# A change to a kernel

A Trainium2 kernel in raw Bass. Each change is traced through the code before it is run; then its result is given, and at the end why.

## The inputs

From the reference program:

~~~python
D_MODEL = 1024
BATCH = 1
SEQ = 512
DEPTH = 1
ATT_HEADS = 8
ATT_HEAD_DIM = 64
IDX_HEADS = 8
IDX_HEAD_DIM = 64
TOPK_MAX = 256
Q_BLOCK = 128
RET_HEADS = 4
RET_HEAD_DIM = 128
RET_CHUNK = 128
ROPE_THETA = 10000.0
ATT_WIDTH = ATT_HEADS * ATT_HEAD_DIM
RET_WIDTH = RET_HEADS * RET_HEAD_DIM
MIX_WIDTH = ATT_WIDTH + RET_WIDTH
IN_SPLITS = (ATT_WIDTH, ATT_WIDTH, ATT_WIDTH, IDX_HEADS * IDX_HEAD_DIM, IDX_HEAD_DIM, IDX_HEADS,
             RET_WIDTH, RET_WIDTH, RET_WIDTH, RET_WIDTH)
IN_WIDTH = sum(IN_SPLITS)
N_GROUPS = 4
EXPERTS_PER_GROUP = 8
N_EXPERTS = N_GROUPS * EXPERTS_PER_GROUP
EXPERT_TOPK = 2
D_EXPERT = 256
N_MOD = 6
EPS = 1e-6
kernel_name = 'hybrid_dsa_retention_hmoe_block'
_drawn_inputs = setup_inputs
def setup_inputs(seed: int = 0) -> dict:
    key = jax.random.key(seed)
    ks = jax.random.split(key, 20)
    f32 = jnp.float32
    nrm = lambda k, shape, s: jax.random.normal(k, shape, f32) * s
    L = DEPTH
    x = jax.random.normal(ks[0], (BATCH, SEQ, D_MODEL), f32)
    c = jax.random.normal(ks[1], (BATCH, D_MODEL), f32)
    positions = (jax.random.randint(ks[2], (BATCH, 1), 0, 1024) + jnp.arange(SEQ)[None, :]).astype(jnp.int32)
    return {
        'x': x,
        'c': c,
        'positions': positions,
        'g_pre_mix': 1.0 + nrm(ks[3], (L, D_MODEL), 0.05),
        'w_ada': nrm(ks[4], (L, D_MODEL, N_MOD * D_MODEL), 0.5 * D_MODEL ** -0.5),
        'b_ada': nrm(ks[5], (L, N_MOD * D_MODEL), 0.02),
        'w_in': nrm(ks[6], (L, D_MODEL, IN_WIDTH), D_MODEL ** -0.5),
        'w_out': nrm(ks[7], (L, MIX_WIDTH, D_MODEL), MIX_WIDTH ** -0.5),
        'g_post_mix': 1.0 + nrm(ks[8], (L, D_MODEL), 0.05),
        'g_pre_ffn': 1.0 + nrm(ks[9], (L, D_MODEL), 0.05),
        'w_group': nrm(ks[10], (L, D_MODEL, N_GROUPS), D_MODEL ** -0.5),
        'b_group': nrm(ks[11], (L, N_GROUPS), 0.01),
        'w_expert': nrm(ks[12], (L, D_MODEL, N_EXPERTS), D_MODEL ** -0.5),
        'b_expert': nrm(ks[13], (L, N_EXPERTS), 0.01),
        'w_gate_exp': nrm(ks[14], (L, N_EXPERTS, D_MODEL, D_EXPERT), D_MODEL ** -0.5),
        'w_up_exp': nrm(ks[15], (L, N_EXPERTS, D_MODEL, D_EXPERT), D_MODEL ** -0.5),
        'w_down_exp': nrm(ks[16], (L, N_EXPERTS, D_EXPERT, D_MODEL), D_EXPERT ** -0.5),
        'g_post_ffn': 1.0 + nrm(ks[17], (L, D_MODEL), 0.05),
    }
def setup_inputs(seed=0):
    import zlib
    import numpy as np
    out = dict(_drawn_inputs(seed))
    spreads = {}
    factors = {'b_group': 3.057, 'b_expert': 2.802, 'g_post_ffn': 3.832}
    for name, (base, spread) in spreads.items():
        noise = np.random.default_rng([zlib.crc32(name.encode()), seed]).standard_normal(out[name].shape)
        drawn = base * np.exp(spread * noise) if base else spread * noise
        out[name] = __import__('jax').numpy.asarray(drawn.astype(out[name].dtype))
    for name, factor in factors.items():
        out[name] = (out[name] * factor).astype(out[name].dtype)
    return out
~~~

## The kernel

This version passes the check below. Parts that the changes do not touch are left out, as marked.

~~~python
from contextlib import ExitStack
import math
import numpy as np
import concourse.bass as bass
from concourse import mybir
P = 128
D = 1024
S = 512
NB = S // P
KD = D // P
HEADS, DH = 8, 64
RHEADS, RDH = 4, 128
# ... lines 13 to 22 left out
MAGIC = 1.5 * 2.0 ** 23
TWO_PI = (6.28125, 0.0019350051879882812, 3.019916050268e-07)
HALF = P // 2
# ... lines 26 to 47 left out
GU_LANDED = {p: sum(64 if q in SOON else 32 for q in ORDER[:POS[p] + 1] if GU_SLOT[q] == GU_SLOT[p]) for p in ORDER}
# ... lines 49 to 52 left out
NOBODY = 8 * S
# ... lines 54 to 64 left out
I32 = mybir.dt.int32
U32 = mybir.dt.uint32
COL = {"qa": 0, "ka": 512, "va": 1024, "qi": 1536, "kw": 2048, "qr": 2120, "kr": 2632, "vr": 3144, "gr": 3656}
KW = DH + HEADS
KINDS = ["qi", "kw", "ka", "qa", "va", "qr", "kr", "vr", "gr"]
TURNED = ("qi", "kw", "ka", "qa", "qr", "kr")
def last_block(kind):
    return 0 if kind == "kw" else NB - 1
PROJECTED = [(kind, b) for kind in KINDS for b in range(last_block(kind) + 1)]
ITEMS = ([("ada", 0), ("ada", 1), ("ada", 2), ("ada", 3), ("in", "qi"), ("in", "kw"), ("ada", 4), ("in", "ka"),
          ("ada", 5), ("in", "qa"), ("ada", 6), ("in", "va"), ("ada", 7), ("in", "qr"), ("ada", 8), ("in", "kr"),
# ... lines 76 to 78 left out
ADA_BESIDE = {kind: 4 + i for i, kind in enumerate(k for k in KINDS if k != "kw")}
C_ID, C_CAUSAL, C_LT, C_ONES, C_TRIG, C_IOTA = 0, 128, 256, 384, 512, 516
# ... lines 81 to 85 left out
C_ZERO = C_EPS + 1
NCONST = C_ZERO + 1
def shape_constants():
    c = np.zeros((P, NCONST), np.float32)
    i = np.arange(P)
    c[:, C_ID:C_ID + P] = np.eye(P)
    c[:, C_CAUSAL:C_CAUSAL + P] = np.where(i[None, :] <= i[:, None], 0.0, NEG)
    c[:, C_LT:C_LT + P] = i[:, None] < i[None, :]
# ... lines 94 to 100 stand in the diff
    part, far, a, s = i // HALF, i // 32 % 2, i // 4 % 8, i % 4
    c[:, C_ROW:C_ROW + P] = 2 * (32 * far + 8 * s + a) + part + 1
    c[:, C_EPS] = EPS
    g = 1.0 - 2.0 ** (-5.0 - np.arange(RHEADS))
    diff = np.arange(S)[None, None, :] - i[:, None, None]
    decay = np.where(diff >= 0, np.exp(np.log(g)[None, :, None] * np.maximum(diff, 0)), 0.0) * RDH ** -0.5
    pair = (np.arange(NB)[None, :, None] * P + i[:, None, None]) * 2 + np.arange(2)[None, None, :]
    c[:, C_PAIR:C_PAIR + 2 * NB] = pair.reshape(P, 2 * NB) - NOBODY
    e = np.arange(NE)
    c[:, C_KEY:C_KEY + NE] = NE - 1 - e + np.where(e < FIXED, 2.0 * NE * S * (FIXED - e), 0.0)
    return c, decay.reshape(P, RHEADS * S).astype(np.float32)
IHEADS = [(b, h) for b in range(1, NB) for h in range(HEADS)]
AHEADS = [(b, h) for b in range(NB) for h in range(HEADS)]
class Plan:
    def __init__(self):
        self.bank, self.before, last = {}, {}, {}
        self.tp, self.sc, self.rope, self.unit, self.scores = {}, {}, {}, {}, 0
        self.v = {}
        def use(name, bank, width=1):
            self.bank[name] = bank
            self.before[name] = [last[b] for b in range(bank, bank + width) if b in last]
            for b in range(bank, bank + width):
# ... lines 123 to 139 left out
        idx_from, att_from, ret_from = units.index(("ka", 1)), units.index(("va", 0)), units.index(("gr", 0))
        for n, (s, b) in enumerate(units):
            name = ("unit", s, b)
            if (s, b) == ("ka", 0):
                use(("kwback",), 7)
            self.unit[name] = n
            use(name, n % 2)
            step(*name)
            if s in TURNED:
                self.rope[name] = len(self.rope)
# ... lines 150 to 199 left out
        use(("table",), 7)
# ... lines 201 to 208 left out
def build(nc, t, out):
    plan = Plan()
    steps = plan.steps
    with ExitStack() as ctx:
        def sb(name, words, dt=F32, parts=P):
            return ctx.enter_context(nc.sbuf_tensor(name, [parts, words], dt))
        def sem(name):
            return ctx.enter_context(nc.semaphore(name))
# ... lines 217 to 219 left out
        xs = sb("xs", NB * D)
        hT = sb("hT", KD * S)
        work = sb("work", 4 * 2048 + 512)
        both_bufs = sb("both_bufs", 2048 + 2560)
        ropebuf, retbuf = both_bufs[:, 0:2048], both_bufs[:, 2048:4608]
        rows = sb("rows", 4 * D)
        accB, G1, S2, T2 = (rows[:, i * D:(i + 1) * D] for i in range(4))
        score = sb("score", P * (2 + 3 + 4))
        cst = sb("cst", NCONST)
# ... lines 229 to 234 left out
        ctl = sb("ctl", NOV + 1 + NE, I32)
        gix = sb("gix", 1, U32)
        six = sb("six", 1, U32)
        x3 = xs[:, :].rearrange("p (b d) -> p b d", b=NB)
        hT3 = hT[:, :].rearrange("p (k t) -> p k t", k=KD)
        ident = cst[:, C_ID:C_ID + P]
        ones = cst[:, C_ONES:C_ONES + P]
        qaT = work[:, 0:2048].rearrange("p (c t) -> p c t", c=4)
        kaT = work[:, 2048:4096].rearrange("p (c t) -> p c t", c=4)
        va = work[:, 4096:6144].rearrange("p (b e) -> p b e", b=NB)
        qiT = work[:, 6144:8192].rearrange("p (c t) -> p c t", c=4)
# ... lines 246 to 256 stand in the diff
        mixA = work[:, 6144:8192].rearrange("p (c t) -> p c t", c=4)
        Rsb = work[:, 0:2048].rearrange("p (b e) -> p b e", b=NB)
        def tail(s):
# ... lines 260 to 264 left out
        into.update(qr=qrT, kr=krT)
# ... lines 266 to 268 left out
        def gate_and_up(s):
            if s < RING:
                return ring[:, s * SLOT:s * SLOT + 2 * KD * F]
            return (rows[:, :], both_bufs[:, 0:2 * KD * F], xs[:, 0:2 * KD * F])[s - RING]
# ... lines 273 to 277 left out
        def cols(at, n):
            return sm[:, at:at + n]
# ... lines 280 to 296 left out
        cst_in, c_in, pre_in, post_in = sem("cst_in"), sem("c_in"), sem("pre_in"), sem("post_in")
# ... lines 298 to 303 left out
        x_evA, x_evV, root_set = sem("x_evA"), sem("x_evV"), sem("root_set")
        x_ss, x_r, x_n = sem("x_ss"), sem("x_r"), sem("x_n")
        wout_done = sem("wout_done")
# ... lines 307 to 314 stand in the diff
        relu_ready, relu_used = sem("relu_ready"), sem("relu_used")
        mod_done, mod_ready = sem("mod_done"), sem("mod_ready")
        it_ready, kw_out = sem("it_ready"), sem("kw_out")
# ... lines 318 to 359 left out
        h2_dram = nc.dram_tensor("h2_rows", [S, D], F32, kind="Internal").ap()
        st_dram = nc.dram_tensor("norm_rows", [2, D], F32, kind="Internal").ap()
        y_dram = nc.dram_tensor("pair_rows", [2 * S, D], F32, kind="Internal").ap()
# ... lines 363 to 373 left out
        def prow(ap, n):
            return ap.broadcast_to([P, n])
        block = ctx.enter_context(nc.Block())
        def bank(use):
            return ps[plan.bank[use]]
        def read_out(use):
# ... lines 380 to 384 left out
            if use == ("kwback",):
                return rope_ab, plan.rope[("unit", "ka", 0)] + 1
            if use in plan.rope:
                return rope_ab, plan.rope[use] + 1
            if use in plan.v:
                return v_ready, plan.v[use] + 1
            if kind == "unit":
# ... lines 392 to 400 left out
                    "rank": lambda: (early_ready, 1),
                    "wout": lambda: (mix_n, use[1] + 1)}[kind]()
# ... lines 403 to 408 stand in the diff
            if kind == "ada":
                return ada_done, what + 1
            if kind == "in":
                return unit_done, plan.unit[("unit", what, last_block(what))] + 1
            return wout_done, NB
        def rotated(kind):
            return roped, plan.rope[("unit", kind, last_block(kind))] + 1
# ... lines 416 to 423 stand in the diff
            return evac, plan.tp[use] + 1 - KD
        XG = [work[:, (4 + i) * D:(5 + i) * D] for i in range(GATHERS)]
        XT = [hT[:, (2 + i) * KD * P:(3 + i) * KD * P].rearrange("p (k c) -> p k c", k=KD) for i in range(2)]
# ... lines 427 to 431 left out
        YG = [room[:, i * 2 * D:(i + 1) * 2 * D].rearrange("p (j d) -> p j d", j=2)
              for room in (rows, both_bufs) for i in range(2)]
        BLANK = score[:, 0:D]
        SEL = [score[:, i * S:(i + 1) * S] for i in range(DIRECT)]
        SUM_BANK, SUMMED = (2, 4, 0, 6), 2
# ... lines 437 to 443 left out
        def load_half(sp, e, s, part, signal):
            w = KD * F // 2
            at = gate_and_up(s)
            for m, weights in enumerate((wg_d, wu_d)):
                sp.dma_start(at[:, (2 * m + part) * w:(2 * m + part + 1) * w],
                             pick(weights, e)[:, part * w:(part + 1) * w]).then_inc(signal, 16)
        def load_down(sp, e, s, signal):
            sp.dma_start(down_rows(s), pick(wd_d, e)).then_inc(signal, 16)
        def load_down_half(sp, e, s, part, signal):
            c = slice(part * D, (part + 1) * D)
# ... lines 454 to 459 left out
        def iT(h, j):
            at = (0, 512, 896, 1152)[j] + (h % 2) * 1280
            return retbuf[:, at:at + S - j * P]
        zero = cst[:, C_ZERO:C_ZERO + 1]
        eps = cst[:, C_EPS:C_EPS + 1]
# ... lines 465 to 472 left out
        SMX = [xs[:, i * 512:(i + 1) * 512] for i in range(2)]
        PEX = [xs[:, 1024 + i * 512:1536 + i * 512] for i in range(2)]
# ... lines 475 to 485 left out
        def rt(at, n):
            return score[:, at:at + NB * n].rearrange("p (b n) -> p b n", b=NB)
        def spare(at, n):
            return retbuf[:, 2048 + at:2048 + at + n]
        LG, GMAX, GSUBV, GEXV, GSUM, GTOP = rt(0, 36), rt(144, 1), rt(152, NG), rt(168, NG), rt(184, 1), rt(188, 1)
# ... lines 491 to 512 left out
        RANK_AT, EARLY_AT = (spare(at, NB * NEARLY).rearrange("p (b n) -> p b n", b=NB) for at in (320, 336))
# ... lines 514 to 518 left out
        def _(sp):
            sp.dma_start(cst[:, :], t["cst"]).then_inc(cst_in, 16)
            for n, (kind, what) in enumerate(ITEMS):
# ... lines 522 to 530 left out
                elif kind == "in":
                    width = KW if what == "kw" else 512
                    sp.dma_start(chunk(n, width), w_in[:, :, COL[what]:COL[what] + width]).then_inc(landed[s], 16)
                else:
                    sp.dma_start(chunk(n), w_out[:, :, what * 512:(what + 1) * 512]).then_inc(landed[s], 16)
# ... lines 536 to 542 stand in the diff
            sp.dma_start(w_router[:, :, NG:NG + NE], w_exp).then_inc(router_in, 16)
            for e in (0, 3):
                sp.wait_ge(*used_up(LAST_IN[e]))
# ... lines 546 to 556 left out
            sp.wait_ge(unit_done, len(plan.unit))
# ... lines 558 to 590 left out
            for part in range(2):
                sp.wait_ge(gu_mm if part else gu_half, 1)
                for place in SOON:
                    load_half(sp, name(place), GU_SLOT[place], part, gu_in[GU_SLOT[place]])
# ... lines 595 to 601 left out
            for part in range(2):
# ... lines 603 to 619 left out
            rows = y_dram.rearrange("(b p j) d -> b p j d", b=NB, j=2)
            for b in range(NB):
                sp.dma_start(YG[b], rows[b]).then_inc(y_back[b], 16)
            sp.wait_ge(gu_mm, NS)
            sp.dma_start(x3[:, NB - 1, :], out_blocks[NB - 1]).then_inc(x_in, 16)
            for part, c in enumerate(HALVES):
                sp.wait_ge(o_add, part + 1)
# ... lines 627 to 632 left out
        def _(pe):
            def chunk_unit(name, b):
# ... lines 635 to 639 left out
                at = tokens(name)
# ... lines 641 to 653 left out
                mm.then_inc(unit_done, 1)
            def turn_weights_back():
                o = take(pe, ("kwback",))
                pe.wait_ge(kw_out, 1)
# ... lines 658 to 661 left out
            def sum_mod(i):
                m, half = i // 2, i % 2
# ... lines 664 to 684 left out
            for b in range(NB):
                if b == NB - 2:
                    sum_mod(RING - 1)
                pe.wait_ge(x_n, b + 1)
# ... lines 689 to 702 left out
            def idx(b, h):
# ... lines 704 to 706 left out
                pe.wait_ge(*rotated("kw"))
                pe.matmul(o[:, 0:n], qiT[lo:lo + DH, h // 2, b * P:(b + 1) * P], kiT[lo:lo + DH, 0:n],
                          start=True, stop=True).then_inc(sc_done, 1)
            def ret_scores(h):
                if h == 0:
                    pe.wait_ge(*rotated("kr"))
# ... lines 713 to 877 left out
            def gate_up(u):
# ... lines 879 to 885 left out
                for k in range(KD):
# ... lines 887 to 893 left out
                    for h, place in enumerate(UNITS[u]):
                        rows = slice(h * n, (h + 1) * n)
# ... lines 896 to 906 left out
            def end_last(u):
# ... lines 908 to 912 left out
                def down_half(i):
# ... lines 914 to 919 left out
                    for n in range(2):
                        o = ps[Y_BANK[(2 * u + n) % 3]]
                        for h, place in enumerate(UNITS[u]):
                            rows = slice(h * r, (h + 1) * r)
# ... lines 924 to 936 left out
            def down(u):
# ... lines 938 to 941 left out
                for n in range(2):
# ... lines 943 to 946 left out
                    for i in range(KF):
                        for h, place in enumerate(UNITS[u]):
                            rows = slice(h * r, (h + 1) * r)
# ... lines 950 to 962 left out
            def overflow(o):
                pe.wait_ge(ov_x, o * 16 + 16)
                rows = XG[0].rearrange("p (q k) -> p k q", k=KD)
                for k in range(KD):
                    mm = pe.transpose(ps[2 + k // 4][:, (k % 4) * P:(k % 4 + 1) * P], rows[:, k, :], ident)
# ... lines 968 to 1014 left out
                collect(NS, b)
        @block.scalar
# ... lines 1017 to 1029 stand in the diff
            for b in range(NB):
                a.activation(xn[:, b, :], x3[:, b, :], ACT.Square, accum_out=ss1[:, b:b + 1]).then_inc(x_ss, 1)
            act.wait_ge(x_ss, NB)
            a.activation(r1, ss1, ACT.Sqrt, bias=eps, scale=1.0 / D).then_inc(rooted, 1)
            act.wait_ge(x_r, 1)
            for b in range(NB):
                a.activation(xn[:, b, :], x3[:, b, :], ACT.Identity, bias=zero, scale=ss1[:, b:b + 1]).then_inc(x_n, 1)
            def bring(use, dst):
                act.wait_ge(tp_done, plan.tp[use] + 1)
                n = dst.shape[1] if len(dst.shape) == 2 else dst.shape[1] * dst.shape[2]
                src = bank(use)[:, 0:n]
                if len(dst.shape) == 3:
                    src = src.rearrange("p (c t) -> p c t", c=dst.shape[1])
                a.activation(dst, src, ACT.Copy).then_inc(evac, 1)
            act.wait_ge(gs_ready, 2)
            for k in range(0, KD, 2):
# ... lines 1046 to 1056 stand in the diff
            act.dma_start(rb[:, NG:NG + NE], prow(t["b_expert"], NE)).then_inc(post_in, 16)
# ... lines 1058 to 1083 stand in the diff
                    act.wait_ge(sc_done, plan.sc[s] + 1)
                    if i >= 2:
                        act.wait_ge(relu_used, i - 1)
                    a.activation(RELU[i % 2][:, 0:n], bank(s)[:, 0:n], ACT.Relu).then_inc(relu_ready, 1)
                elif s[0] == "att":
# ... lines 1089 to 1094 left out
                    a.activation(PEX[u % 2][:, 0:n], SMX[u % 2][:, 0:n], ACT.Exp, bias=nmx[:, u % 2:u % 2 + 1],
                                 scale=-1.0, accum_out=rsum[:, b, h:h + 1]).then_inc(att_exp, 1)
                elif s[0] == "pt":
# ... lines 1098 to 1101 left out
                elif s[0] == "even":
                    for u in (s[1], s[1] + 1):
                        n = (AHEADS[u][0] + 1) * P
                        act.wait_ge(att_inv, u // 2 + 1)
                        a.activation(PEX[u % 2][:, 0:n], PEX[u % 2][:, 0:n], ACT.Identity, bias=zero,
                                     scale=rinv[:, u % 2:u % 2 + 1]).then_inc(att_even, 1)
                elif s[0] == "pv" and AHEADS[s[1]][1] == HEADS - 2:
                    b = AHEADS[s[1]][0]
                    act.wait_ge(o_done, s[1] + 2)
                    a.activation(mixA[:, :, b * P:(b + 1) * P],
                                 bank(("atto", b))[:, :].rearrange("p (c t) -> p c t", c=4), ACT.Copy).then_inc(att_ready, 1)
                elif s[0] == "reto":
                    h = s[1]
                    if h == 0:
                        act.wait_ge(sc_done, plan.sc[("att", NH - 1)] + 1)
                        act.dma_start(G2, prow(t["g_post_ffn"], D)).then_inc(post_in, 16)
                    act.wait_ge(o_done, NH + h + 1)
                    a.activation(Rsb[:, :, h * RDH:(h + 1) * RDH],
                                 bank(s)[:, :].rearrange("p (b e) -> p b e", b=NB), ACT.Copy).then_inc(R_ready, 1)
                elif s[0] == "RETN":
                    act.wait_ge(unit_done, len(plan.unit))
                    act.wait_ge(ret_ss, RHEADS)
                    a.activation(rr, ssr, ACT.Sqrt, bias=eps, scale=1.0 / RDH).then_inc(ret_sq, 1)
                    for b in range(NB):
                        bring(("rett", b), hT3[:, 4:8, b * P:(b + 1) * P])
                elif s[0] == "OUT":
                    for b in range(NB + 1):
                        if b < NB:
                            w = plan.bank[("wout", b)] * 512
# ... lines 1131 to 1133 left out
                            a.activation(rm[:, b:b + 1], ssm[:, b:b + 1], ACT.Sqrt, bias=eps,
                                         scale=1.0 / D).then_inc(rooted, 1)
# ... lines 1136 to 1140 left out
                        if b < NB:
# ... lines 1142 to 1144 left out
                            a.activation(r2[:, b:b + 1], ss2[:, b:b + 1], ACT.Sqrt, bias=eps,
                                         scale=1.0 / D).then_inc(res_sq, 1)
# ... lines 1147 to 1150 left out
            def turned(u):
                if u >= 2:
                    act.wait_ge(gu_mm, u - 1)
                for q in range(2):
                    act.wait_ge(xt_mm, 2 * u + 1 + q)
                    a.activation(XT[u % 2][:, 4 * q:4 * q + 4, :],
                                 ps[XT_BANK[q]][:, :].rearrange("p (k c) -> p k c", k=4), ACT.Copy).then_inc(xt_ev, 1)
            def gated(u):
# ... lines 1159 to 1161 left out
                a.activation(EG[u % 2], ps[GU_BANK[u % 2]][:, 0:F], ACT.Exp, scale=-1.0).then_inc(gu_exp, 1)
            def hid_turned(u):
# ... lines 1164 to 1166 left out
                a.activation(HT[u % 2].rearrange("p i c -> p (i c)"), ps[HT_BANK][:, 0:KF * P],
                             ACT.Copy).then_inc(ht_ev, 1)
            def downed(u):
# ... lines 1170 to 1174 left out
                a.activation(YO[u % 2][:, 0:512], ps[Y_BANK[(2 * u) % 3]][:, :], ACT.Identity, bias=zero,
                             scale=row_wt[:, u:u + 1]).then_inc(y_evA, 1)
# ... lines 1177 to 1180 left out
            def overflow(o):
                act.wait_ge(ov_turned, o + 1)
                for q in range(2):
                    ins = a.activation(XT[0][:, 4 * q:4 * q + 4, :],
                                       ps[2 + q][:, :].rearrange("p (k c) -> p k c", k=4), ACT.Copy)
                ins.then_inc(ov_brought, 1)
                act.wait_ge(ov_gu, o + 1)
                a.activation(EG[1], ps[4][:, 0:F], ACT.Exp, scale=-1.0).then_inc(ov_exp, 1)
                act.wait_ge(ov_ht, o + 1)
                a.activation(HT[0].rearrange("p i c -> p (i c)"), ps[HT_BANK][:, 0:KF * P], ACT.Copy).then_inc(ov_htev, 1)
                act.wait_ge(ov_y, o + 1)
                act.wait_ge(ov_ix, o * 3 + 3)
                a.activation(YO[0][:, 0:512], ps[6][:, :], ACT.Identity, bias=zero, scale=over_wt).then_inc(ov_evA, 1)
# ... lines 1194 to 1206 left out
            for i in range(KF):
                act.wait_ge(ht_mm, NU + i)
                a.activation(HT[(NU - 1) % 2][:, i, :], ps[HT_BANK][:, i * P:(i + 1) * P], ACT.Copy).then_inc(ht_ev, 1)
            downed(NU - 1)
            a.activation(yr, eps.to_broadcast([P, NB]), ACT.Sqrt, bias=eps).then_inc(root_set, 1)
            act.wait_ge(root_set, 2)
            for b in range(NB):
# ... lines 1214 to 1216 left out
                a.activation(yr[:, b:b + 1], yss[:, b:b + 1], ACT.Sqrt, bias=eps, scale=1.0 / D).then_inc(y_sq, 1)
                if b == NB - 2:
                    act.wait_ge(y_inv, b + 1)
                    a.activation(YG[b][:, 1, :], YG[b][:, 1, :], ACT.Identity, bias=zero,
                                 scale=yss[:, b:b + 1]).then_inc(y_scaled, 1)
        @block.vector
        def _(dve):
            v = nc.vector
            chained = [0]
            def link(ins):
                chained[0] += 1
                ins.then_inc(v_chain, 1)
                dve.wait_ge(v_chain, chained[0])
            def relay(ins, s, n):
                ins.then_inc(s, 1)
                dve.wait_ge(s, n)
            dve.wait_ge(cst_in, 16)
            dve.wait_ge(c_in, 16)
# ... lines 1235 to 1238 left out
            def ada(i, piece, pieces):
                m, half = i // 2, i % 2
                acc = (accA[:, m, :] if m < 2 else accB)[:, half * 512:(half + 1) * 512]
                w = chunk(AT[("ada", i)])
                if m < 2:
                    if pieces == 4 and piece == 0:
                        dve.wait_ge(quarter_in, 16)
                    else:
                        dve.wait_ge((half_in, landed)[2 * piece // pieces][AT[("ada", i)]], 16)
                elif piece == 0:
                    land(dve, AT[("ada", i)])
                if piece == 0:
                    if m >= 2 and half == 0:
                        dve.wait_ge(bias_in, 16 * (m - 1))
                for k in range(piece * KD // pieces, (piece + 1) * KD // pieces):
                    if m < 2 and k == 0:
                        ins = v.tensor_scalar(acc, w[:, 0, :], sc_[:, 0:1], None, ALU.mult)
                    else:
                        ins = v.scalar_tensor_tensor(out=acc, in0=w[:, k, :], scalar=sc_[:, k:k + 1], in1=acc,
                                                     op0=ALU.mult, op1=ALU.add)
                    if k < KD - 1:
# ... lines 1260 to 1278 stand in the diff
                    if (i, piece) == (RING - 1, 2):
                        dve.wait_ge(rooted, 1)
                        v.reciprocal(ss1, r1).then_inc(x_r, 1)
                    ada(i, piece, pieces)
            dve.wait_ge(pre_in, 32)
            dve.wait_ge(modA_done, 2)
            o = bank(("modA",))
            v.tensor_tensor(sh1, o[:, 0:KD], cb[:, 0:KD], ALU.add).then_inc(gs_ready, 1)
            link(v.tensor_tensor(modA_s[:, 0:KD], o[:, KD:2 * KD], cb[:, KD:2 * KD], ALU.add))
            relay(v.scalar_tensor_tensor(out=gs1, in0=modA_s[:, 0:KD], scalar=1.0, in1=cg, op0=ALU.add,
                                         op1=ALU.mult), gs_ready, 2)
            for k in range(1, KD, 2):
# ... lines 1291 to 1297 stand in the diff
                table = 1 if kind in ("qr", "kr") else 0
                rows = slice(0, DH if kind == "kw" else P)
# ... lines 1300 to 1318 stand in the diff
            def topk():
                for b in range(1, NB):
                    m = mask_of(b)
# ... lines 1322 to 1344 left out
            def logits(b):
                dve.wait_ge(router_done, b + 1)
                o = bank(("router", b))
                if b == 0:
                    link(v.tensor_tensor(rb[:, :], o[:, 36:72], rb[:, :], ALU.add))
                ins = v.scalar_tensor_tensor(out=LG[:, b, :], in0=o[:, 0:36], scalar=ss2[:, b:b + 1],
                                             in1=rb[:, :], op0=ALU.mult, op1=ALU.add)
                relay(ins, lg_ready, b + 1)
            def routing():
                def numbers(n):
                    return cst[:, C_IOTA:C_IOTA + n].unsqueeze(1).to_broadcast([P, NB, n])
# ... lines 1356 to 1361 left out
                v.tensor_tensor(GSUBV, LG[:, :, 0:NG], GMAX.to_broadcast([P, NB, NG]), ALU.subtract).then_inc(g_sub, 1)
# ... lines 1363 to 1377 left out
                v.tensor_tensor(DSUB, BEST[:, :, 1:2], BEST[:, :, 0:1], ALU.subtract).then_inc(d_sub, 1)
# ... lines 1379 to 1417 left out
                for n in range(2):
                    c = slice(n * 512, (n + 1) * 512)
                    v.tensor_tensor(G2[:, c], bank(("MOD", 5, n))[:, :], G2[:, c], ALU.mult).then_inc(mod_ready, 1)
# ... lines 1421 to 1486 left out
                v.tensor_tensor(IN_ROW, in_pairs(ROW, P),
                                cst[:, C_ROW:C_ROW + P].unsqueeze(1).to_broadcast([P, 2 * NB, P]), ALU.is_equal)
                v.tensor_tensor(IN_WT, IN_TILE, in_pairs(wts, NT), ALU.mult)
                v.tensor_tensor(IN_TILE, IN_TILE, cst[:, C_PAIR:C_PAIR + 2 * NB].unsqueeze(2).to_broadcast(
                    [P, 2 * NB, NT]), ALU.mult).then_inc(slot_ready, 1)
                link(v.tensor_tensor(OVC, BINC.unsqueeze(1).to_broadcast([P, NOV, NE]),
                                cst[:, C_IOTA:C_IOTA + NOV].unsqueeze(2).to_broadcast([P, NOV, NE]), ALU.is_le))
# ... lines 1494 to 1498 left out
                v.tensor_copy(row_wt, bank(("table",))[:, NT:2 * NT]).then_inc(wt_ready, 1)
                link(v.tensor_scalar(pid_t[:, FIRST_UNITS:NT], bank(("table",))[:, FIRST_UNITS:NT], float(NOBODY), None,
# ... lines 1501 to 1504 left out
            for s in steps:
                if s in plan.rope:
                    rotate(s)
                elif s in plan.v:
                    pass
                elif s[0] == "unit":
                    pass
                elif s[0] == "gate":
# ... lines 1513 to 1516 left out
                    relay(v.tensor_tensor(gr[:, b, :], bank(("unit", "gr", b))[:, :], gr[:, b, :], ALU.mult), g_ready,
                          b + 1)
                elif s[0] == "idx":
# ... lines 1520 to 1529 left out
                    if h == HEADS - 1:
                        link(v.tensor_tensor(m[:, b * P:n], m[:, b * P:n], cst[:, C_CAUSAL:C_CAUSAL + P], ALU.add))
                elif s[0] == "att":
# ... lines 1533 to 1536 left out
                    if u == 0:
                        dve.wait_ge(x_n, NB)
                    if u >= 2:
                        dve.wait_ge(att_exp, u - 1)
                    v.tensor_tensor_reduce(SMX[u % 2][:, 0:n], bank(s)[:, 0:n], mask_of(b),
                                           -ATT_SCALE, 3.0e38, ALU.add, ALU.min,
                                           nmx[:, u % 2:u % 2 + 1]).then_inc(att_max, 1)
                elif s[0] == "even":
                    b, h = AHEADS[s[1]]
                    dve.wait_ge(att_exp, s[1] + 2)
                    if s[1] >= 2:
                        dve.wait_ge(att_even, s[1])
# ... lines 1549 to 1555 stand in the diff
                elif s[0] == "ret":
                    h = s[1]
                    if h == 0:
# ... lines 1559 to 1563 left out
                    for j in range(NB):
                        n = S - j * P
                        dve.wait_ge(sc_done, plan.sc[("ret", h, j)] + 1)
                        v.tensor_tensor(iT(h, j), bank(("ret", h, j))[:, 0:n], decay[:, h, 0:n],
                                        ALU.mult).then_inc(it_ready, 1)
                elif s[0] == "reto":
                    h = s[1]
                    if h == 0:
                        dve.wait_ge(roped, len(plan.rope))
                    dve.wait_ge(R_ready, h + 1)
                    R = Rsb[:, :, h * RDH:(h + 1) * RDH]
                    sq = ropebuf[:, 0:NB * RDH].rearrange("p (b e) -> p b e", b=NB)
                    link(v.tensor_tensor(sq, R, R, ALU.mult))
                    relay(v.tensor_reduce(ssr[:, h * NB:(h + 1) * NB], sq, AX, ALU.add), ret_ss, h + 1)
                    if h == 2:
                        for g in range(3):
                            Rg = Rsb[:, 0:NB - 1, g * RDH:(g + 1) * RDH]
                            ins = v.tensor_tensor(Rg, Rg, gr[:, 0:NB - 1, g * RDH:(g + 1) * RDH], ALU.mult)
                        link(ins)
                    elif h == 3:
# ... lines 1584 to 1586 left out
                elif s[0] == "RETN":
# ... lines 1588 to 1594 left out
                elif s[0] == "MOD":
# ... lines 1596 to 1601 left out
                    for n in range(2):
                        c = slice(n * 512, (n + 1) * 512)
                        o = bank(("MOD", m, n))
                        if m == 2:
                            ins = v.tensor_tensor(G1[:, c], o, G1[:, c], ALU.mult)
                        elif m == 3:
                            ins = v.tensor_copy(T2[:, c], o)
                        elif m == 4:
                            ins = v.scalar_tensor_tensor(out=S2[:, c], in0=o, scalar=1.0, in1=S2[:, c], op0=ALU.add,
                                                         op1=ALU.mult)
                        ins.then_inc(mod_ready, 1)
                elif s[0] == "OUT":
                    shift_router()
                    for b in range(NB):
# ... lines 1616 to 1635 left out
                        v.tensor_tensor(H2[b % 2], H2[b % 2], T2, ALU.add).then_inc(h2_ready, 1)
# ... lines 1637 to 1669 left out
            def select():
                dve.wait_ge(blank_out, 16 * DIRECT)
                link(v.tensor_copy(tok_f, tok_t[:, NS:NU]))
                for i in range(DIRECT):
                    for b in range(NB):
                        ins = v.tensor_scalar(SEL[i][:, b * P:(b + 1) * P], cst[:, C_IOTA:C_IOTA + P], float(b * P),
                                              tok_f[:, i:i + 1], ALU.add, ALU.is_equal)
                ins.then_inc(sel_ready, 1)
# ... lines 1678 to 1705 left out
            def combine(b):
                y = YG[b]
                dve.wait_ge(sel_done, b + 1)
                at = SUM_BANK[b] * 512
                relay(v.tensor_tensor(y[:, 0, :], y[:, 0, :], psum[:, at:at + D], ALU.add), y_sum, b + 1)
# ... lines 1711 to 1716 left out
            def scale(b):
# ... lines 1718 to 1725 left out
            scale(0)
# ... lines 1727 to 1729 left out
            scale(1)
# ... lines 1731 to 1740 left out
        def _(pool):
            g = nc.gpsimd
            def rotate(s):
# ... lines 1744 to 1752 stand in the diff
            g.memset(accB, 0.0).then_inc(accB_clear, 1)
            bias(2)
            for s in steps:
                if s in plan.rope:
                    rotate(s)
                if s[0] == "MOD" and s[1] < 5:
                    bias(s[1] + 1)
            pool.wait_ge(mod_ready, 6)
            pool.dma_start(st_dram[0:1, :], S2[0:1, :]).then_inc(st_out, 16)
            pool.dma_start(st_dram[1:2, :], T2[0:1, :]).then_inc(st_out, 16)
# ... lines 1763 to 1770 left out
            token_bound, pair_bound = g.to_reg(S - 1), g.to_reg(2 * S - 1)
# ... lines 1772 to 1832 left out
def kernel(**inputs):
# ... lines 1834 to 1836 left out
    cst, decay = shape_constants()
    given = {name: np.ascontiguousarray(inputs[name]) for name in INPUTS}
    given.update(cst=cst, decay=decay)
# ... lines 1840 to 1847 left out
~~~

## The check

Each version is built for the chip and then run in the instruction-level simulator with its race detector on. The run must end, and the outputs must be finite and agree with the reference within bounds. A version can fail by a data race, a semaphore race, a deadlock, NaN or inf, wrong values, a read of memory that it has not written, or a refusal by the build. The simulator fills memory that was never written with NaN and refuses most reads of bytes that still belong to an earlier tile.

## Change 1, to the kernel above

~~~diff
--- before.py
+++ after.py
@@ -94,7 +94,7 @@
     c[:, C_ONES:C_ONES + P] = 1.0
     for n, half in enumerate((DH // 2, RDH // 2)):
         c[:, C_TRIG + 2 * n] = np.float32(10000.0) ** (-(i % half).astype(np.float32) / np.float32(half))
-        c[:, C_TRIG + 2 * n + 1] = np.where(i // half % 2 == 0, 1.0, -1.0)
+        c[:, C_TRIG + 2 * n + 1] = np.where(i // half % 2 == 0, -1.0, 1.0)
     c[:, C_IOTA:C_IOTA + P + 1] = np.arange(P + 1)
     p = np.arange(NEARLY)
     c[:, C_FIX:C_FIX + NEARLY] = P * (p // 2) + p % 2 + 1
@@ -246,11 +246,10 @@
         kiT = work[:, 8192:8704]
         head_wts = retbuf[DH:KW, 0:S]
         into = {"qi": qiT, "ka": kaT, "qa": qaT}
-        trig = xs[:, 2048:4096].rearrange("p (n f t) -> p n f t", n=2, f=2)
-        posi = ropebuf[:, 0:S].bitcast(I32)
-        posf, turns = xs[:, 0:S], xs[:, S:2 * S]
-        CROSS = [ropebuf[:, i * S:(i + 1) * S] for i in range(2)]
+        trig = [home.rearrange("p (f t) -> p f t", f=2) for home in (ropebuf[:, 0:2 * S], xs[:, 2048:2048 + 2 * S])]
         SWAPPED = [ropebuf[:, (2 + i) * S:(3 + i) * S] for i in range(2)]
+        posi = SWAPPED[0].bitcast(I32)
+        posf, turns = T2[:, 0:S], T2[:, S:2 * S]
         decay = xs[:, 2048:4096].rearrange("p (h t) -> p h t", h=RHEADS)
         xn = work[:, 0:4096].rearrange("p (b d) -> p b d", b=NB)
         accA = work[:, 4096:6144].rearrange("p (m n) -> p m n", m=2)
@@ -307,8 +306,7 @@
         ang_ready, trig_ready = sem("ang_ready"), sem("trig_ready")
         modA_done, gs_ready = sem("modA_done"), sem("gs_ready")
         unit_done, tp_done, sc_done, o_done = sem("unit_done"), sem("tp_done"), sem("sc_done"), sem("o_done")
-        rope_ab, roped, swapped, pos_in = (sem("rope_ab"), sem("roped"), [sem("swapped0"), sem("swapped1")],
-                                                       sem("pos_in"))
+        rope_ab, roped, swapped, crossed = (sem("rope_ab"), sem("roped"), sem("swapped"), sem("crossed"))
         evac = sem("evac")
         v_ready = sem("v_ready")
         g_exp, g_ready = sem("g_exp"), sem("g_ready")
@@ -403,6 +401,8 @@
         def take(pe, use):
             for earlier in plan.before[use]:
                 pe.wait_ge(*read_out(earlier))
+                if earlier in plan.rope:
+                    pe.wait_ge(swapped, plan.rope[earlier] + 1)
             return ps[plan.bank[use]]
         def used_up(item):
             kind, what = item
@@ -416,8 +416,6 @@
         def pieces(kind):
             half = (RDH if kind in ("qr", "kr") else DH) // 2
             return [slice(at, at + half) for at in range(0, P, half)]
-        def swaps_to(r):
-            return sum(16 * len(pieces(u[1])) for u, n in plan.rope.items() if n <= r and n % 2 == r % 2)
         def tokens(kind):
             return slice(P if kind == "qi" else 0, S)
         def brought(use):
@@ -536,7 +534,7 @@
                 if (kind, what) == ("ada", 2):
                     sp.dma_start(x3, t["x"].rearrange("a (b p) d -> (a p) b d", p=P)).then_inc(x_in, 16)
                 if (kind, what) == ("in", "gr"):
-                    sp.wait_ge(rope_ab, len(plan.rope))
+                    sp.wait_ge(roped, len(plan.rope))
                     sp.dma_start(xs[:, 2048:4096], t["decay"]).then_inc(decay_in, 16)
             sp.wait_ge(sc_done, plan.sc[("idx",) + IHEADS[-1]] + 1)
             sp.dma_start(w_router[:, :, 0:NG], w_grp).then_inc(router_in, 16)
@@ -1017,13 +1015,19 @@
         def _(act):
             a = nc.scalar
             act.dma_start(cc, t["c"].rearrange("a (p k) -> (a p) k", k=KD)).then_inc(c_in, 16)
-            act.dma_start(posi, prow(t["positions"], S)).then_inc(pos_in, 16)
+            act.dma_start(posi, prow(t["positions"], S)).then_inc(c_in, 16)
             act.dma_start(cg, pcol("g_pre_mix")).then_inc(pre_in, 16)
             act.dma_start(cb.rearrange("p (m k) -> p m k", m=2),
                           b_ada[0:2, :].rearrange("m (p k) -> p m k", k=KD)).then_inc(pre_in, 16)
             act.wait_ge(c_in, 16)
             a.activation(ctmp[:, 0:8], cc, ACT.Exp, scale=-1.0).then_inc(c_exp, 1)
+            def sines(n):
+                act.wait_ge(ang_ready, n + 1)
+                a.activation(trig[n][:, 1, :], trig[n][:, 1, :], ACT.Sin, bias=zero,
+                             scale=cst[:, C_TRIG + 2 * n + 1:C_TRIG + 2 * n + 2]).then_inc(trig_ready, 1)
+                a.activation(trig[n][:, 0, :], trig[n][:, 0, :], ACT.Sin).then_inc(trig_ready, 1)
             act.wait_ge(cst_in, 16)
+            sines(0)
             a.activation(r1, eps.to_broadcast([P, NB]), ACT.Sqrt, bias=eps).then_inc(root_set, 1)
             act.wait_ge(root_set, 1)
             act.wait_ge(x_in, 16)
@@ -1046,11 +1050,6 @@
                 act.wait_ge(tp_done, k + 1)
                 a.activation(hT3[:, k, :], bank(("x", k))[:, :], ACT.Identity, bias=sh1[:, k:k + 1],
                              scale=gs1[:, k:k + 1]).then_inc(x_evA, 1)
-            for n in range(2):
-                act.wait_ge(ang_ready, n + 1)
-                a.activation(trig[:, n, 1, :], trig[:, n, 1, :], ACT.Sin, bias=zero,
-                             scale=cst[:, C_TRIG + 2 * n + 1:C_TRIG + 2 * n + 2]).then_inc(trig_ready, 1)
-                a.activation(trig[:, n, 0, :], trig[:, n, 0, :], ACT.Sin).then_inc(trig_ready, 1)
             act.dma_start(G1, prow(t["g_post_mix"], D)).then_inc(post_in, 16)
             act.dma_start(S2, prow(t["g_pre_ffn"], D)).then_inc(post_in, 16)
             act.dma_start(rb[:, 0:NG], prow(t["b_group"], NG)).then_inc(post_in, 16)
@@ -1058,26 +1057,28 @@
             def swap(s):
                 kind = s[1]
                 r, at = plan.rope[s], tokens(kind)
-                act.wait_ge(rope_ab, r + 1)
+                act.wait_ge(unit_done, plan.unit[s] + 1)
+                if kind == "kw":
+                    a.activation(head_wts, bank(s)[DH:KW, :], ACT.Copy).then_inc(kw_out, 1)
                 if r >= 2:
                     act.wait_ge(roped, r - 1)
                 rows = pieces(kind)
                 for n, here in enumerate(rows):
                     there = rows[(n ^ 1) % 2] if kind == "kw" else rows[n ^ 1]
-                    act.dma_start(SWAPPED[r % 2][here, at], CROSS[r % 2][there, at]).then_inc(swapped[r % 2], 16)
+                    ins = a.activation(SWAPPED[r % 2][here, at], bank(s)[there, at], ACT.Copy)
+                ins.then_inc(swapped, 1)
             for s in steps:
                 if s in plan.v:
                     name, b = s[1:]
                     act.wait_ge(unit_done, plan.unit[s] + 1)
                     a.activation((vr if name == "vr" else va)[:, b, :], bank(s)[:, :], ACT.Copy).then_inc(v_ready, 1)
-                elif s == ("unit", "kw", 0):
-                    act.wait_ge(unit_done, plan.unit[s] + 1)
-                    a.activation(head_wts, bank(s)[DH:KW, :], ACT.Copy).then_inc(kw_out, 1)
+                elif s in plan.rope:
+                    swap(s)
                 elif s[0] == "unit" and s[1] == "gr":
                     act.wait_ge(unit_done, plan.unit[s] + 1)
                     a.activation(gr[:, s[2], :], bank(s)[:, :], ACT.Exp, scale=-1.0).then_inc(g_exp, 1)
-                elif s[0] == "sums" and s[1] in TURNED:
-                    swap(("unit",) + s[1:])
+                elif s == ("sums", "ka", 0):
+                    sines(1)
                 elif s[0] == "idx":
                     b, h = s[1:]
                     i, n = IHEADS.index((b, h)), (b + 1) * P
@@ -1260,19 +1261,19 @@
                         link(ins)
                 if piece == pieces - 1:
                     ins.then_inc(ada_done, 1)
-            def angles():
-                dve.wait_ge(pos_in, 16)
-                link(v.tensor_copy(posf, posi))
-                for n in range(2):
-                    cos, sin = trig[:, n, 0, :], trig[:, n, 1, :]
-                    link(v.tensor_scalar(sin, posf, cst[:, C_TRIG + 2 * n:C_TRIG + 2 * n + 1], None, ALU.mult))
-                    link(v.tensor_scalar(turns, sin, 1.0 / (2 * math.pi), MAGIC, ALU.mult, ALU.add))
-                    link(v.tensor_scalar(turns, turns, MAGIC, None, ALU.subtract))
-                    for part in TWO_PI:
-                        link(v.scalar_tensor_tensor(out=sin, in0=turns, scalar=-part, in1=sin, op0=ALU.mult, op1=ALU.add))
-                    link(v.tensor_scalar(sin, sin, 3.1415925, -3.1415925, ALU.min, ALU.max))
-                    link(v.scalar_tensor_tensor(out=cos, in0=sin, scalar=-1.0, in1=sin, op0=ALU.mult, op1=ALU.min))
-                    v.tensor_scalar(cos, cos, math.pi / 2, None, ALU.add).then_inc(ang_ready, 1)
+            def angles(n):
+                cos, sin = trig[n][:, 0, :], trig[n][:, 1, :]
+                link(v.tensor_scalar(sin, posf, cst[:, C_TRIG + 2 * n:C_TRIG + 2 * n + 1], None, ALU.mult))
+                link(v.tensor_scalar(turns, sin, 1.0 / (2 * math.pi), MAGIC, ALU.mult, ALU.add))
+                link(v.tensor_scalar(turns, turns, MAGIC, None, ALU.subtract))
+                for part in TWO_PI:
+                    link(v.scalar_tensor_tensor(out=sin, in0=turns, scalar=-part, in1=sin, op0=ALU.mult, op1=ALU.add))
+                link(v.tensor_scalar(sin, sin, 3.1415925, -3.1415925, ALU.min, ALU.max))
+                link(v.scalar_tensor_tensor(out=cos, in0=sin, scalar=-1.0, in1=sin, op0=ALU.mult, op1=ALU.min))
+                v.tensor_scalar(cos, cos, math.pi / 2, None, ALU.add).then_inc(ang_ready, 1)
+            dve.wait_ge(c_in, 32)
+            link(v.tensor_copy(posf, posi))
+            angles(0)
             for i in range(RING):
                 pieces = 4 if i == RING - 1 else 2
                 for piece in range(pieces):
@@ -1291,7 +1292,6 @@
                 dve.wait_ge(tp_done, k + 1)
                 v.tensor_scalar(hT3[:, k, :], bank(("x", k))[:, :], gs1[:, k:k + 1], sh1[:, k:k + 1], ALU.mult,
                                 ALU.add).then_inc(x_evV, 1)
-            angles()
             def rotate(s):
                 kind, g = s[1:]
                 r, at = plan.rope[s], tokens(kind)
@@ -1300,19 +1300,15 @@
                 dst = kiT if kind == "kw" else into[kind][:, g, :]
                 dve.wait_ge(unit_done, plan.unit[s] + 1)
                 dve.wait_ge(trig_ready, 2 * table + 2)
-                if r >= 2:
-                    dve.wait_ge(roped, r - 1)
-                if kind == "kw":
-                    dve.wait_ge(kw_out, 1)
                 if (kind, g) == ("ka", 0):
                     dve.wait_ge(kw_turned, 1)
                     back = bank(("kwback",))[:, 0:NB * HEADS].rearrange("p (b h) -> p b h", b=NB)
                     link(v.tensor_scalar(wi, back, IDX_SCALE, None, ALU.mult))
                 o = bank(s)[rows, at]
-                v.tensor_tensor(dst[rows, at], o, trig[rows, table, 0, at], ALU.mult)
+                ins = v.tensor_tensor(dst[rows, at], o, trig[table][rows, 0, at], ALU.mult)
                 if kind == "kw":
-                    v.tensor_tensor(dst[DH:2 * DH, :], o, trig[rows, table, 0, :], ALU.mult)
-                v.tensor_tensor(CROSS[r % 2][rows, at], o, trig[rows, table, 1, at], ALU.mult).then_inc(rope_ab, 1)
+                    ins = v.tensor_tensor(dst[DH:2 * DH, :], o, trig[table][rows, 0, :], ALU.mult)
+                ins.then_inc(rope_ab, 1)
             def mask_of(b):
                 at = (None, 0, 256, 640)[b]
                 return cst[:, C_CAUSAL:C_CAUSAL + P] if b == 0 else score[:, at:at + (b + 1) * P]
@@ -1549,7 +1545,10 @@
                     v.reciprocal(rinv, rsum[:, b, h:h + 2]).then_inc(att_inv, 1)
                 elif s[0] == "sums":
                     kind, b = s[1:]
-                    if kind != "kw" and b < NB - 1:
+                    if kind == "kw":
+                        dve.wait_ge(x_n, NB)
+                        angles(1)
+                    elif b < NB - 1:
                         ada(ADA_BESIDE[kind], b, NB - 1)
                 elif s[0] == "keys":
                     select_keys({"qa": 4, "va": 4, "qr": 2, "kr": 2}.get(s[1], 0))
@@ -1744,9 +1743,14 @@
                 kind, b = s[1:]
                 r, at = plan.rope[s], tokens(kind)
                 dst = (kiT if kind == "kw" else into[kind][:, b, :])[:, at]
+                other = SWAPPED[r % 2][:, at]
+                table = 1 if kind in ("qr", "kr") else 0
+                pool.wait_ge(trig_ready, 2 * table + 2)
+                pool.wait_ge(swapped, r + 1)
+                g.tensor_tensor(other, other, trig[table][:, 1, at], ALU.mult).then_inc(crossed, 1)
+                pool.wait_ge(crossed, r + 1)
                 pool.wait_ge(rope_ab, r + 1)
-                pool.wait_ge(swapped[r % 2], swaps_to(r))
-                g.tensor_tensor(dst, dst, SWAPPED[r % 2][:, at], ALU.add).then_inc(roped, 1)
+                g.tensor_tensor(dst, dst, other, ALU.add).then_inc(roped, 1)
             def bias(m):
                 pool.wait_ge(accB_clear, m - 1)
                 pool.dma_start(accB[0:1, :], b_ada[m:m + 1, :]).then_inc(bias_in, 16)
~~~

### Trace

**Step 1, the hunks in order.**
- `C_TRIG + 2n + 1`: the sign becomes -1 on the first half of each head and +1 on the second.
- `trig` becomes two tiles, `ropebuf[:, 0:1024]` and `xs[:, 2048:3072]`. `CROSS` goes. `posi` moves to `SWAPPED[0]` (ropebuf 1024:1536), and `posf`/`turns` move to `T2`.
- Semaphores: `pos_in` goes, `swapped` becomes one semaphore, `crossed` is new.
- `take` also waits on `swapped`; `swaps_to` goes.
- The decay load waits on `roped` instead of `rope_ab`.
- ACT: the `posi` DMA increments `c_in`; `sines(0)` runs early and `sines(1)` at `("sums","ka",0)`; `swap` reads PSUM with ACT copies instead of DMAs.
- DVE: `angles(0)` runs before the ada loop and `angles(1)` at `("sums","kw",...)`. `rotate` loses its `roped` and `kw_out` waits and its second product.
- Pool: `rotate` gains the sine product.

**Step 2, sign and arithmetic.** Before, the source row was multiplied by signed sine and then moved. Source row 0 (+1) went to row 32, and source row 32 (-1) went to row 0. Now the move comes first and the destination row's sign applies: row 0 gets -x[32]·sin, and row 32 gets +x[0]·sin. The values are the same. For `qr`, half is 64 and the pieces are 0:64 and 64:128, so this holds there too. For `kw`, the sources for n = 0..3 are rows 32, 0, 32, 0. All 128 rows of `other` are written, from the 64 valid PSUM rows, and the trig rows repeat with period 32. The arithmetic closes.

**Step 3, operands.** `SWAPPED[r % 2][here, at]` and `bank(s)[there, at]` start at partitions 0, 32, 64 or 96, ScalarE may read PSUM, and the output is fp32 SBUF. The Pool product has only SBUF operands: `other` and `trig[table][:, 1, at]`. No Pool operand is in PSUM.

**Step 4, is `posi` overwritten before it is read?** DVE copies it to `posf` with `link`, then runs `angles(0)`. ACT runs `sines(0)`, behind `act.wait_ge(ang_ready, n + 1)` with value 1, before any step. Swap r = 0 writes `SWAPPED[0]` later in ACT's stream, so that reuse is ordered.

**Step 5, does `trig[1]` hit the live x block 2?** `angles(1)` is behind `dve.wait_ge(x_n, NB)`, the last ACT reads of x3. `sines(1)` waits for `ang_ready` 2. `SMX` and `PEX` use xs 0:2048 and so stay below it. Decay lands only after `sp.wait_ge(roped, len(plan.rope))`. The final Pool add follows both `crossed` and `rope_ab`, so all trig reads have finished by then.
`posf` lives in `T2` until `angles(1)`. The printed `T2` writer, MOD 3, is also DVE and comes later. Other uses inside omitted lines are not visible.

**Step 6, reuse of `SWAPPED`.** At r = 0 and 1 there is no wait. At r = 2, `act.wait_ge(roped, 1)` means rotation 0 is finished. At the last r, `roped >= r - 1` again covers r-2. Pool waits `swapped >= r + 1`, multiplies, waits `crossed >= r + 1`, waits `rope_ab >= r + 1`, then adds. The removed DVE `roped` wait protected only `CROSS`, which no longer exists.

**Step 7, can the new order hang?** DVE reaches `angles(1)` in the `kw` sums step, and ACT asks for it in `("sums","ka",0)`. ACT's `x_n` increments all come before its step loop. Rotations of `qi`, `kw`, `ka` and `qa` need `trig_ready` 2, which `sines(0)` gives. `qr` and `kr` need 4, after `sines(1)`. The step positions are partly in omitted lines, but `KINDS` places `kw` before `ka` and both before `qr`. No cycle appears.

**Step 8, who reads the unit's bank now?** For r = 0, `("unit","qi",0)` sits in bank 0. DVE waits `unit_done` and `trig_ready`, then multiplies from `bank(s)`. ACT waits only `unit_done` and copies from the same bank. Nothing orders the two. For `kw` the old line `dve.wait_ge(kw_out, 1)` kept ACT's `head_wts` read apart from DVE, and it is gone. The Trainium skill's PSUM page says that ScalarE and VectorE reads of one bank × quadrant at once raise `PSUM_COLLISION` and return wrong data. This hazard stays open on hardware. Whether the detector flags two reads is not shown by the printed code. PE reuse itself is safe, because `take` waits both `rope_ab` and `swapped`.

**Step 9, the shared `c_in`.** ACT issues in sequence:
- `act.dma_start(cc, ...).then_inc(c_in, 16)`
- `act.dma_start(posi, ...).then_inc(c_in, 16)`

Then comes `act.wait_ge(c_in, 16)`, followed by `a.activation(ctmp[:, 0:8], cc, ACT.Exp, ...)`. Nothing stands between the two DMAs, so both are in flight and the total is 32. DVE also keeps `dve.wait_ge(c_in, 16)` before its first uses of this data. Is 16 proof that `cc` landed? The Trainium skill's DMA page says completion on one issuing engine is not FIFO, and that two in-flight DMAs sharing a semaphore can fill each other's count. So sixteen units may come wholly or partly from `posi`. The Exp could then read `cc` before it is written.
The later `dve.wait_ge(c_in, 32)` is sound for DVE, since 32 is the total. It does not protect ACT's Exp: ACT passes 16 before any DVE action. Previously `posi` had its own `pos_in`, and `c_in` had one producer. The fault is real and sits in ACT's first compute instruction.

**Step 10, comparison with neighbouring counts.** `pre_in` has two DMAs in flight and is waited at 32, its total. `bias_in` rises in steps of 16, but each bias DMA is held by `accB_clear`. Neither resembles a partial wait with both DMAs outstanding, so the `c_in` wait at 16 has no such protection.

**Step 11, weighing.** Two faults stand. The wait on `c_in` at 16 can be met by different increments, is present from the program's start, and is met first. The unordered ACT and DVE reads of one PSUM bank come later, at the first rotation. The arithmetic, the lifetimes of `trig`, `posi` and `SWAPPED`, and the order of steps all close. The forecast is a failure reported as a semaphore race on `c_in`, with a PSUM bank conflict as the next most likely report.

Verdict before the run: it fails with a semaphore race (chance of passing: 11 in 100).

### Result

The version failed with a semaphore race.

~~~text
SemaphoreRace: Activation (I-2791) waits for semaphore $103 c_in >= 16, which can be met by Activation (I-2786) (incremented it to 16) and also by Activation (I-2787) (incremented it to 32): on hardware the wait may pass after either.
~~~

## Trying a fix

Step 9 found this fault. Both Activation instructions named are DMA starts: I-2786 is the `cc` load and I-2787 the `posi` load, while I-2791 waits for 16 of their shared 32 on `c_in`. A separate `pos_in` repairs both waits at 16; printed `pre_in` waits use their total.

~~~diff
--- before.py
+++ after.py
@@ -308,4 +308,5 @@
         unit_done, tp_done, sc_done, o_done = sem("unit_done"), sem("tp_done"), sem("sc_done"), sem("o_done")
         rope_ab, roped, swapped, crossed = (sem("rope_ab"), sem("roped"), sem("swapped"), sem("crossed"))
+        pos_in = sem("pos_in")
         evac = sem("evac")
         v_ready = sem("v_ready")
@@ -1016,5 +1017,5 @@
             a = nc.scalar
             act.dma_start(cc, t["c"].rearrange("a (p k) -> (a p) k", k=KD)).then_inc(c_in, 16)
-            act.dma_start(posi, prow(t["positions"], S)).then_inc(c_in, 16)
+            act.dma_start(posi, prow(t["positions"], S)).then_inc(pos_in, 16)
             act.dma_start(cg, pcol("g_pre_mix")).then_inc(pre_in, 16)
             act.dma_start(cb.rearrange("p (m k) -> p m k", m=2),
@@ -1272,5 +1273,5 @@
                 link(v.scalar_tensor_tensor(out=cos, in0=sin, scalar=-1.0, in1=sin, op0=ALU.mult, op1=ALU.min))
                 v.tensor_scalar(cos, cos, math.pi / 2, None, ALU.add).then_inc(ang_ready, 1)
-            dve.wait_ge(c_in, 32)
+            dve.wait_ge(pos_in, 16)
             link(v.tensor_copy(posf, posi))
             angles(0)
~~~

`c_in` again has one producer, so 16 proves that `cc` landed, and `pos_in` 16 proves the same of `posi`. The extra semaphore brings the count back to that of the kernel before the change. The hidden risk is the unordered ACT and DVE reads of one PSUM bank from step 8, or a reuse of `T2` or `xs` in left-out lines. A pass is more likely than not. Chance of passing: 74 in 100.

The patched version failed with a data race.

~~~text
PsumBankConflict: PSUM bank conflict (core 0): DVE READ(psum) and the earlier Activation READ(psum) both use PSUM bank 0, partitions 0-31, and nothing orders them: the earlier instruction is Activation instruction #27 and engine DVE is only synchronized with Activation instructions through #21. Two engines may not access one 2048-byte PSUM bank within the same 32-partition quadrant at the same time, reads included and whether or not their bytes overlap (here partitions 0-31 on Activation and 0-127 on DVE): the bank is one single-ported RAM per partition and the hardware does not arbitrate. On trn2 the NEFF runs to completion and NRT reports TRAINIUM_NC_ERROR_TYPE_PSUM_COLLISION (NRT_EXEC_COMPLETED_WITH_ERR, code 1004), a colliding read can return corrupted data and a colliding Activation or DVE write is mostly dropped; measured for every pairing of a PE write, an Activation read or write and a DVE read or write in one block, clean across quadrants and across banks. Order the two with a semaphore wait, or put them on different banks. (neuron-cc's scheduler fences such pairs, in a pass
~~~

### A second try, on top of the first

The first fault is gone: `c_in` is no longer reported, and the hazard of step 8 that it hid now shows. The message is cut at its end. It names a DVE read and the earlier Activation instruction #27, both in bank 0; DVE is synchronized with Activation only through #21. `swap` copies `bank(s)` after `unit_done`, while `rotate` multiplies from that bank after `unit_done` and `trig_ready`; for `("unit", "qi", 0)` that is bank 0, partitions 0-31 on Activation and 0-127 on DVE. The change moved the ACT side from `CROSS` to PSUM and dropped `kw_out` from DVE. The repair has to order each pair. A DVE wait for `swapped` at `r + 1` covers every rotation, and for `kw` also the earlier `head_wts` copy.

~~~diff
--- before.py
+++ after.py
@@ -1302,4 +1302,5 @@
                 dve.wait_ge(unit_done, plan.unit[s] + 1)
                 dve.wait_ge(trig_ready, 2 * table + 2)
+                dve.wait_ge(swapped, r + 1)
                 if (kind, g) == ("ka", 0):
                     dve.wait_ge(kw_turned, 1)
~~~

All ACT reads of a unit's bank now end before DVE's first read of it, and `take` still holds PE behind both. `swap` at `r` waits only for `roped` at `r - 1`, so for rotation `r - 2`, which needs nothing of DVE's current rotation; no cycle shows in the printed order. What is left is a cycle through left-out step positions, or a further fault in the reuse of `T2` or `xs`. Chance of passing: 80 in 100.

The patched version passed the check.

The run confirms that both reports are gone and that the left-out step order builds no deadlock; the patched version was not run on a chip. The added wait cures the bank conflict by putting DVE's products of a unit after ACT's copies of that same unit; copies and products of different units may still overlap. The second forecast's "waits only for `roped`" is false: `swap` also has `act.wait_ge(unit_done, plan.unit[s] + 1)`. The cycle it feared through left-out positions was a guess.

## Why change 1 failed

The message states the checker's rule for `c_in`. The Trainium skill's DMA page states the chip's rule: completion is not FIFO per issuing engine, and two DMAs in flight on one semaphore can fill each other's count. Before the change the separate `pos_in` protected the wait at 16. On a chip the Exp may read `cc` before it has fully landed. Not run there.

The second rule is the PSUM page's: two engines may not use one bank in the same 32-partition quadrant at once, and two reads count. Before the change the swap DMAs took their data from `CROSS` in SBUF. The `head_wts` copy reads partitions 64-71 and DVE's `kw` products read partitions 0-63, which are other quadrants, so the dropped `kw_out` wait does not by itself make a collision; the new swap copies do. On a chip such reads raise `PSUM_COLLISION` and can return wrong data. Not run there.

The trace in hindsight. The forecast was right. Step 9 decided it.

Step 2 says that the trig rows repeat with period 32. That is true of the cosine but not of the signed sine, whose sign alternates every 32 rows and so repeats with period 64. The `kw` arithmetic still closes, because rows 64-127 take the same signs as rows 0-63.

Steps 5, 7 and 10 rest partly on left-out lines: other users of `T2`, the step order, and the sites of `accB_clear`.

Step 8's main finding holds as well, though its `head_wts` read is no part of the hazard, and the first try's run settles the question it left open: the checker does flag two reads of one bank. Step 11 placed this as the next most likely report, and it came once `c_in` was mended. In the patched version `dve.wait_ge(swapped, r + 1)` puts the DVE reads after ACT's copies.

To carry over. When a change moves a second DMA onto an existing semaphore, recount every wait on that semaphore, on all engines. With both DMAs in flight, a wait for one DMA's share does not show which one landed. When a change gives a PSUM bank a second reading engine, order the two engines' reads wherever both touch the same 32-partition quadrant, or put them on different banks.
